# A change to a kernel

A Trainium2 kernel in Tile. Each change is traced through the code before it is run; then its result is given, and at the end why.

## The inputs

From the reference program:

~~~python
D_MODEL = 1024
BATCH = 1
SEQ = 256
DEPTH = 2
N_MIXERS = 2
N_RWKV_LAYERS = (DEPTH + 1) // 2
N_DSA_LAYERS = DEPTH // 2
N_META = 16
D_FF = 2816
NORM_EPS = 1e-6
HEAD_DIM = 64
ROPE_DIM = HEAD_DIM // 4
ROPE_THETA = 500000.0
RWKV_HEADS = D_MODEL // HEAD_DIM
D_DECAY_LORA = 64
D_AAA_LORA = 64
D_GATE_LORA = 160
RWKV_LN_EPS = 64e-5
ATT_HEADS = D_MODEL // HEAD_DIM
ATT_KV_HEADS = 4
ATT_GROUP = ATT_HEADS // ATT_KV_HEADS
IDX_HEADS = 8
IDX_DIM = 64
TOPK_MAX = 256
Q_BLOCK = 128
ATT_Q_W = ATT_HEADS * HEAD_DIM
ATT_KV_W = ATT_KV_HEADS * HEAD_DIM
IDX_Q_W = IDX_HEADS * IDX_DIM
ATT_SPLITS = (ATT_Q_W, ATT_Q_W + ATT_KV_W, ATT_Q_W + 2 * ATT_KV_W,
              ATT_Q_W + 2 * ATT_KV_W + IDX_Q_W, ATT_Q_W + 2 * ATT_KV_W + IDX_Q_W + IDX_DIM)
ATT_IN_W = ATT_Q_W + 2 * ATT_KV_W + IDX_Q_W + IDX_DIM + IDX_HEADS
DEPTH_2 = 1
RET_HEADS = 4
RET_DV = D_MODEL // RET_HEADS
RET_DK = RET_DV // 2
RET_CHUNK = 128
SC_WIDTH = D_MODEL
CONV_WIDTH = 3
NSA_DH = 64
WINDOW = 512
def setup_inputs(seed=0):
    out = dict(first_inputs(seed))
    for name, value in second_inputs(seed + 1).items():
        if name != "x":
            out[name + "_2"] = value
    return out
def setup_inputs(seed=0):
    import zlib
    import numpy as np
    out = dict(_drawn_inputs(seed))
    spreads = {}
    factors = {'rk_w1': 2.879,
     'rk_w2': 3.019,
     'rk_k_k': 2.696,
     'at_q_g': 8.0,
     'at_k_g': 8.0,
     'attn_norm_w_2': 3.171,
     'ret_norm_w_2': 39.097,
     'nsa_cmp_pos_2': 200.0,
     'ffn_norm_w_2': 15.925,
     'final_norm_w_2': 20.354,
     'nsa_cmp_w1_2': 3.472,
     'nsa_cmp_w2_2': 3.124}
    for name, (base, spread) in spreads.items():
        noise = np.random.default_rng([zlib.crc32(name.encode()), seed]).standard_normal(out[name].shape)
        drawn = base * np.exp(spread * noise) if base else spread * noise
        out[name] = __import__('jax').numpy.asarray(drawn.astype(out[name].dtype))
    for name, factor in factors.items():
        out[name] = (out[name] * factor).astype(out[name].dtype)
    return out
~~~

## The kernel

This version passes the check below. Parts that the changes do not touch are left out, as marked.

~~~python
import math
from contextlib import ExitStack
import numpy as np
import concourse.bass as bass
import concourse.bacc as bacc
import concourse.tile as tile
from concourse import mybir
F32 = mybir.dt.float32
F32R = mybir.dt.float32r
I32 = mybir.dt.int32
AF = mybir.ActivationFunctionType
OP = mybir.AluOpType
AX = mybir.AxisListType
PSUM = bass.MemoryType.PSUM
D = 1024
T = 272
S = 256
M0 = 16
FF = 2816
KC = 8
NEG = -1e30
CDEC = math.exp(-0.5)
def constants():
# ... lines 24 to 28 left out
    hsel = np.zeros((128, 4, 32), f)
    back = np.zeros((128, 4, 128), f)
# ... lines 31 to 60 left out
    ed = np.concatenate([np.tile(np.eye(64), (1, 2)), np.zeros((64, 128))], 0)
    out["c_dsa"] = np.concatenate([np.tile(c64, (2, 1)), np.tile(s64, (2, 1)), r128, dup, ca, cb, ed], 1).astype(f)
    theta = 10000.0 ** (-np.linspace(0.0, 1.0, 64))
    ang = np.arange(S)[:, None] * theta[None, :]
    cr = np.tile(np.cos(ang).T, (2, 1)); sr = np.tile(np.sin(ang).T, (2, 1))
# ... lines 66 to 84 left out
class Program:
    BT = 16
    HT = 8
    def __init__(self, nc, n_blocks, debug=()):
# ... lines 89 to 93 left out
        dt = lambda n, s, kind="ExternalInput": nc.dram_tensor(n, s, F32, kind=kind).ap()
# ... lines 95 to 104 left out
        scratch = lambda n, s: nc.dram_tensor(n, s, F32, kind="Internal").ap()
        self.d_blk, self.d_blk4 = scratch("blk", (128, 1024)), scratch("blk4", (16, 256))
        self.d_inv, self.d_inv4 = scratch("inv", (2, 128, 1024)), scratch("inv4", (16, 256))
    VECS = (
# ... lines 109 to 113 left out
    def n_vecs(self):
        n = 0
        for name, c in self.VECS:
            self.vec_names[name] = n
            n += c
        return n
    def v(self, name, c=0, rows=slice(0, 128)):
        i = self.vec_names[name] + c
        return self.vecs[rows, i:i + 1]
    def open_stream(self):
        self.cur = None
        self.pos = self.rot = self.fetched = 0
        self.blocks = {}
        self.q = self.nc.sync
        self.turn = self.on_pool = 0
    def load(self, n=1):
        for _ in range(n):
            b = self.fetched
            if b >= self.d_w.shape[0]:
                return
            self.fetched += 1
            raw = self.p_raw.tile([128, self.BT * 128], F32, name="raw", tag="raw", bufs=self.RAW)
            w = self.HT * 128 if b == 0 else self.BT * 128
            for o in range(0, self.BT * 128, w):
                self.q.dma_start(out=raw[:, o:o + w], in_=self.d_w[b, :, o:o + w])
            self.blocks[b] = raw
    def half(self, specs):
# ... lines 141 to 152 left out
        hi = self.p_spl.tile([128, self.HT, 128], F32R, name="whi", tag="whi", bufs=self.SPL)
        lo = self.p_spl.tile([128, self.HT, 128], F32R, name="wlo", tag="wlo", bufs=self.SPL)
# ... lines 155 to 163 left out
    def mm3(self, p, w, i, x, first, last):
        hi, lo = w
        nc = self.nc
        nc.tensor.matmul(p, hi[:, i], x[0], start=first, stop=False)
        nc.tensor.matmul(p, hi[:, i], x[1], start=False, stop=False)
        nc.tensor.matmul(p, lo[:, i], x[0], start=False, stop=last)
    def ps(self, name="mm"):
        return self.p_ps.tile([128, 512], F32, name="ps_" + name, tag=name, bufs={"mm": 4, "ax": 3, "po": 1}[name])
    def gemm(self, specs, X, N):
        p = self.ps()
        w = self.half(specs)
        for k in range(len(specs)):
            self.mm3(p[:, :N], w, k, X[k], k == 0, k == len(specs) - 1)
        return p[:, :N]
    def col(self, name, lead, m, n=KC, k0=0, cols=None, rows=None):
        cols = cols if cols is not None else (m * 128, 128)
        if rows is not None:
            return [(name, lead, rows[k], cols) for k in range(n)]
        return [(name, lead, ((k0 + k) * 128, 128), cols) for k in range(n)]
    def t(self, shape=None, dt=F32, bufs=None, name="t"):
        shape = shape or [128, T]
        return self.p_tmp.tile(shape, dt, name=name, tag="t", bufs=bufs or self.TMP)
    def lab(self, n):
        pass
    def dump(self, name, ap):
        if name in self.debug:
            shape = tuple(ap.shape)
            d = self.nc.dram_tensor("dbg_" + name, shape, F32, kind="ExternalOutput").ap()
            self.nc.sync.dma_start(out=d, in_=ap)
            self.dumps.append("dbg_" + name)
    def rsqrt(self, ms, y, t):
        v = self.nc.vector
        v.tensor_scalar(t.bitcast(I32), ms.bitcast(I32), 1, None, op0=OP.arith_shift_right)
        v.tensor_scalar(y.bitcast(I32), t.bitcast(I32), -1, 0x5F3759DF, op0=OP.mult, op1=OP.add)
        for _ in range(3):
            v.tensor_mul(t, y, y)
            v.scalar_tensor_tensor(t, t, -0.5, ms, op0=OP.mult, op1=OP.mult)
            v.scalar_tensor_tensor(y, t, 1.5, y, op0=OP.add, op1=OP.mult)
    def split_x(self, hi, lo, src, scale=1.0):
        nc = self.nc
        nc.scalar.activation(hi, src, AF.Copy, scale=scale)
        if isinstance(scale, float) and scale == 1.0:
            nc.vector.tensor_sub(lo, src, hi.bitcast(F32))
        else:
            nc.vector.scalar_tensor_tensor(lo, src, scale, hi.bitcast(F32), op0=OP.mult, op1=OP.subtract)
    def x_tiles(self):
        X = []
        self.xt = []
        for i in range(2):
            hi = self.p_x.tile([128, 4, T], F32R, name=f"xh{i}", tag=f"xh{i}")
            lo = self.p_x.tile([128, 4, T], F32R, name=f"xl{i}", tag=f"xl{i}")
            self.xt += [hi, lo]
            for c in range(4):
                X.append((hi[:, c], lo[:, c]))
        return X
    def rsqrt_pool(self, ms, y, t):
        g = self.nc.gpsimd
        g.tensor_scalar(y.bitcast(I32), ms.bitcast(I32), -0.5, 1597463007.0, op0=OP.mult, op1=OP.add)
        for _ in range(3):
            g.tensor_mul(t, y, y)
            g.tensor_mul(t, t, ms)
            g.tensor_scalar(t, t, -0.5, 1.5, op0=OP.mult, op1=OP.add)
            g.tensor_mul(y, y, t)
    def sumsq(self, t0, copy=True, act=False):
        nc = self.nc
        A, G, PE = nc.scalar, nc.gpsimd, nc.tensor
# ... lines 230 to 244 left out
        p = self.ps("ax")
# ... lines 246 to 248 left out
        r = [self.p_x.tile([128, 4], F32, name=x, tag=x, bufs=2)[:, :nb] for x in ("rms", "rt", "rtm")]
# ... lines 250 to 252 left out
        p = self.ps("ax")
# ... lines 254 to 264 left out
        y = self.p_x.tile([128, T], F32, name="rstd", tag="rstd", bufs=1)[:, :n]
        A.activation(y, p[:, :n], AF.Copy)
        return y
    def norm_x(self, g, t0, act=False):
        n = T - t0
        X = [(a[:, :n], b[:, :n]) for a, b in self.x_tiles()]
        for c in range(KC):
            self.split_x(X[c][0], X[c][1], self.h[c][:, t0:], self.v(g, c))
        return X, self.sumsq(t0, act=act)
    def ffn(self, layer, idx, g, t0=0):
        nc = self.nc
        n = T - t0
        with ExitStack() as es:
            P = es.enter_context(self.tc.tile_pool(name="ffn", bufs=1))
            X, rstd = self.norm_x(g, t0, (layer, idx) == (0, 0))
            H = []
            for j in range(22):
# ... lines 282 to 288 left out
                hh = P.tile([128, n], F32R, name=f"hh{j}")
                hl = P.tile([128, n], F32R, name=f"hl{j}")
# ... lines 291 to 304 left out
    def rwkv(self):
        nc, tc = self.nc, self.tc
        V, A, G, PE = nc.vector, nc.scalar, nc.gpsimd, nc.tensor
        es = ExitStack()
        P0 = es.enter_context(tc.tile_pool(name="rk0", bufs=1))
        half = lambda name: [P0.tile([128, 4, T], F32, name=f"{name}{i}", tag=f"{name}{i}") for i in range(2)]
        sig, aa, kk, kr = (half(x) for x in ("sig", "aa", "kk", "kr"))
        sg, sgb = P0.tile([128, T], F32, name="sg"), P0.tile([128, T], F32, name="sgb")
        cw = P0.tile([128, 528], F32, name="c_wkv")
# ... lines 314 to 316 left out
        omx = P0.tile([128, 48], F32, name="omx")
# ... lines 318 to 320 left out
        hb = P0.tile([128, 32], F32, name="hb")
# ... lines 322 to 324 left out
        hn = [P0.tile([128, 320], F32, name=f"hn{c}", tag=f"hv{c}") for c in range(KC)]
        rstd = self.sumsq(0, False, True)
# ... lines 327 to 329 left out
        def mixed(i, c):
            x = self.t(name="xm")
            V.scalar_tensor_tensor(x, dh[c], self.v(f"mix{i}", c), hn[c][:, 1:T + 1], op0=OP.mult, op1=OP.add)
            return x
        def head_rsqrt(squares, op, a, b):
            blk = [(o, min(o, T - 128)) for o in range(0, T, 128)]
            ps = self.ps("ax")
# ... lines 337 to 344 left out
            ps = self.ps("ax")
# ... lines 346 to 351 left out
        def mixed_x(i, tag):
            X = self.x_tiles()
            tmp = [P0.tile([128, 4, T], F32, name="xm", tag=f"{tag}{hf}") for hf in range(2)]
# ... lines 355 to 367 left out
        with ExitStack() as e1:
            P1 = e1.enter_context(tc.tile_pool(name="rk1", bufs=1))
            sm = P1.tile([128, 4096], F32, name="sm")
# ... lines 371 to 375 left out
            for c in range(KC):
                d = P1.tile([128, T], F32, name=f"dh{c}")
                (G if c % 2 else V).tensor_sub(d, hn[c][:, :T], hn[c][:, 1:T + 1])
                dh.append(d)
            pl = self.ps("ax")
# ... lines 381 to 387 left out
            X = mixed_x(2, "rr")
            for m in range(8):
                for o, arr in ((0, sig), (64, aa)):
                    p = self.ps("ax")
# ... lines 392 to 394 left out
            p1, p2 = self.ps("po"), self.ps("mm")
# ... lines 396 to 403 left out
            for hf in range(2):
                cs = P0.tile([128, 4, T], F32, name="cs", tag=f"gg{hf}")
# ... lines 406 to 412 left out
        P2 = es.enter_context(tc.tile_pool(name="rk2", bufs=1))
        CH = [(c * 64, 64) for c in range(4)] + [(256, 16)]
        own = lambda par: slice(64 * par, 64 * par + 64)
        W, LK, PC, N, N4, AR = [], [], [], [], [], []
        lk4 = self.p_x.tile([128, 2, 4, 2, 16], F32, name="lk4", tag="rstd")
        LK4 = [lk4[:, hf] for hf in range(2)]
        gmb = gmask.rearrange("p (a s) -> p a s", a=2)
        for hf in range(2):
            self.lab(f"k{hf}")
            w = P2.tile([128, 4, 2, 2, T], F32, name=f"W{hf}", tag=f"W{hf}")
            lk = P2.tile([128, 4, 4, 2, 64], F32, name=f"LK{hf}")
            pc = P2.tile([128, 4, 4], F32, name=f"PC{hf}")
# ... lines 425 to 427 left out
            pi = P0.tile([128, 4, T], F32, name="pi", tag=f"rr{hf}")
# ... lines 429 to 433 left out
            SQ = []
            for q in range(4):
# ... lines 436 to 438 left out
                A.activation(pp(kk, m), p, AF.Copy, scale=self.v("k_k", m))
                sq = self.t(name="kk2")
                A.activation(sq, pp(kk, m), AF.Square)
                SQ.append(sq)
                f = self.t(name="kf")
                A.activation(f, pp(aa, m), AF.Identity, scale=hb[:, 16 + m:17 + m], bias=hb[:, 24 + m:25 + m])
# ... lines 445 to 452 left out
            for q in range(4):
                p = self.ps("ax")
                PE.matmul(p[:, :T], self.back[0:8, q], inv, start=True, stop=True)
                for par in range(2):
                    r = own(par)
# ... lines 458 to 462 left out
            n = P0.tile([128, 4, 256], F32, name=f"N{hf}", tag=f"kk{hf}")
            n4 = P2.tile([128, 4, 16], F32, name="Ne", tag=f"Ne{hf}")
# ... lines 465 to 467 left out
                p = self.ps("ax")
# ... lines 469 to 473 left out
            p = self.ps("ax")
# ... lines 475 to 478 left out
            for par in range(2):
                r = slice(64 * par, 64 * par + 16)
                V.tensor_mul(n4[r], p[r, 0:64].rearrange("p (q s) -> p q s", q=4), gmb[r, None, 0, 0:16].to_broadcast([16, 4, 16]))
            self.lab("dma")
# ... lines 483 to 496 left out
        nbt = self.p_raw.tile([128, 2, 32, 32], F32, name="nb", tag="raw", bufs=self.RAW)
# ... lines 498 to 516 left out
        X = mixed_x(0, "rr")
# ... lines 518 to 521 left out
        for hf in range(2):
            w, lk, lk4 = W[hf], LK[hf], LK4[hf]
            ar = P0.tile([128, 4, T], F32, name=f"AR{hf}", tag=f"sig{hf}")
# ... lines 525 to 532 left out
            for q in range(4):
                for par in range(2):
                    r, ro = own(par), own(1 - par)
                    p = self.ps("mm").rearrange("p (c a s) -> p c a s", c=4, a=2)
                    for c in range(4):
                        PE.matmul(p[:, c], lk[r, q, c].rearrange("p o s -> p (o s)"), w[r, q, par, :, c * 64:c * 64 + 64], start=True, stop=True)
                    V.tensor_mul(ar[r, q, 0:256].rearrange("p (c s) -> p c s", c=4), p[r, :, 1], gmb[r, None, 1].to_broadcast([64, 4, 64]))
                    o = w[ro, q, par, :, 0:256].rearrange("p a (c s) -> p c a s", c=4)
                    if par:
                        V.tensor_mul(o, p[ro], gmb[ro, None].to_broadcast([64, 4, 2, 64]))
                    else:
                        A.activation(o, p[ro], AF.Copy)
                        G.tensor_mul(o, o, gmb[ro, None].to_broadcast([64, 4, 2, 64]))
            p4 = [self.ps("mm")[:, 0:128].rearrange("p (q a s) -> p q a s", q=4, a=2) for _ in range(2)]
            for par in range(2):
                for q in range(4):
                    for o in range(2):
                        PE.matmul(p4[par][64 * o:64 * o + 16, q], lk4[own(par), q, o], w[own(par), q, par, :, 256:], start=True, stop=True)
                r, ro = (slice(64 * o, 64 * o + 16) for o in (par, 1 - par))
                V.tensor_mul(ar[r, :, 256:], p4[par][r, :, 1], gmb[r, None, 1, 0:16].to_broadcast([16, 4, 16]))
                V.tensor_mul(w[ro, :, par, :, 256:], p4[par][ro], gmb[ro, None, :, 0:16].to_broadcast([16, 4, 2, 16]))
        self.lab("invback")
        XI, TI = [], []
        for hf in range(2):
            xi = P0.tile([128, 4, 256], F32, name=f"X{hf}", tag=f"aa{hf}")
            xe = P2.tile([128, 4, 16], F32, name="Xe", tag=f"Ne{hf}")
            ti = P0.tile([128, 4, 4, 2, 32], F32, name=f"T{hf}", tag=f"kr{hf}")
# ... lines 560 to 573 left out
        X = mixed_x(3, "gg")
        self.lab("v")
        vv = [P0.tile([128, 320], F32, name=f"vv{m}", tag=f"hv{m}") for m in range(8)]
# ... lines 577 to 582 left out
        gw = self.p_raw.tile([128, 1280], F32, name="gw", tag="raw", bufs=self.RAW)
        nc.sync.dma_start(out=gw, in_=self.d_small[:, 4096:5376])
        gg = half("gg")
        def bonus(hf):
            self.lab("bonus")
            for m in range(4 * hf, 4 * hf + 4):
                p = self.ps("po")
                PE.matmul(p[:, :T], self.bones, pp(rr, m), start=True, stop=True)
                V.tensor_mul(pp(rr, m), vv[m][:, :T], p[:, :T])
        def gate(hf):
            self.lab("g2")
            for m in range(4 * hf, 4 * hf + 4):
                p = self.ps("po")
                r = slice(32 * (m % 4), 32 * (m % 4) + 32)
                PE.matmul(p[:, :T], gw[:, m * 128:(m + 1) * 128], sg, start=True, stop=False)
                PE.matmul(p[:, :T], gw[r, 1024 + m // 4 * 128:1024 + m // 4 * 128 + 128], sgb[r], start=False, stop=True)
                V.scalar_tensor_tensor(pp(rr, m), pp(rr, m), self.v("lnx_b", m), p[:, :T], op0=OP.add, op1=OP.mult)
                A.activation(pp(gg, m), p[:, :T], AF.Copy, scale=self.v("lnx_g", m))
        self.lab("bkt")
        for hf in range(2):
            for q in range(4):
                l4 = LK[hf][:, q].rearrange("p c o s -> p c (o s)")
                p = self.ps("ax")
# ... lines 606 to 608 left out
        vt = self.p_raw.tile([128, 4, 2, 4, 64], F32, name="vt", tag="raw", bufs=self.RAW)
        vt4 = [self.t([128, 4, 64], name="vt4") for _ in range(2)]
        VT = [[vt[:, c, hf] for hf in range(2)] for c in range(4)] + [vt4]
        def values(hf):
            self.lab("vt")
            for c in range(5):
                p = self.ps("ax")
                for q in range(4):
                    for par in range(2):
                        PE.matmul(p[own(1 - par), q * 64:(q + 1) * 64], vv[hf * 4 + q][:, c * 64:c * 64 + 64],
                                  centre[:, 64 * par:64 * par + 64], start=True, stop=True)
                A.activation(VT[c][hf], p[:, 0:256].rearrange("p (q i) -> p q i", q=4), AF.Copy)
        def blocks(hf):
            self.lab("l64")
            n, xi, ti = N[hf], XI[hf][0], TI[hf]
            z = self.p_x.tile([128, 4, 4, 64], F32, name="z", tag=f"xl{hf}")
            G.memset(z, 0.0)
            for q2 in range(2):
                pz = self.ps("ax")[:, 0:512].rearrange("p (q c r s) -> p q c r s", q=2, c=4, r=2)
                qs = slice(2 * q2, 2 * q2 + 2)
                for q in range(2):
                    for c in range(4):
                        PE.matmul(pz[0:32, q, c], n[:, 2 * q2 + q, c * 64 + 32:c * 64 + 64], ti[:, 2 * q2 + q, c], start=True, stop=True)
                A.copy(z[32:64, qs, :, 0:32], pz[0:32, :, :, 0])
                V.tensor_copy(z[96:128, qs, :, 32:64], pz[0:32, :, :, 1])
            px = self.ps("ax")[:, 0:512].rearrange("p (q c s) -> p q c s", q=4, c=4)
            for q in range(4):
                for c in range(4):
                    PE.matmul(px[0:64, q, c], z[:, q, c], xi[:, q, c * 64 + 32:c * 64 + 64], start=True, stop=True)
            for par in range(2):
                (A.copy, V.tensor_copy)[par](xi[64 * par:64 * par + 32, :, 0:256].rearrange("p q (c s) -> p q c s", c=4)[:, :, :, 32:64],
                                             px[32 * par:32 * par + 32])
        mvs, uvs = {}, {}
        def states(hf):
            mvs[hf] = P0.tile([128, 2, 4, 2, 64], F32, name="mv", tag=f"kk{hf}")
            uvs[hf] = P0.tile([128, 2, 4, 2, 64], F32, name="uv", tag=f"kr{hf}")
            for par in range(2):
                G.memset(mvs[hf][own(par), 0, :, par], 0.0)
        qi = lambda p: p[:, 0:256].rearrange("p (q i) -> p q i", q=4)
        YP, MS = {}, {}
        def chunk(c, hf):
            self.lab("scan")
            t0, cl = CH[c]
            tag = ("mm", "ax")[hf]
            w, bk, ar, (xi, xe), pc = W[hf], LK[hf].rearrange("p q c o s -> p q (c o s)"), AR[hf], XI[hf], PC[hf]
            mv, nxt, uv = mvs[hf][:, c % 2], mvs[hf][:, 1 - c % 2], uvs[hf][:, c % 2]
            tt = slice(t0, t0 + cl)
            last = c == 4
            for par in range(2):
                ro = own(1 - par)
                V.tensor_copy(mv[ro, :, par], VT[c][hf][ro])
                G.tensor_copy(uv[ro, :, par], VT[c][hf][ro])
            p = self.ps(tag)
            for q in range(4):
                for par in range(2):
                    PE.matmul(p[64 * par:64 * par + cl, q * 64:(q + 1) * 64], w[:, q, par, 0, tt], mv[:, q, par], start=True, stop=True)
            rh = self.t([128, 256], name="rh")
            if last:
                for par in range(2):
                    r = slice(64 * par, 64 * par + cl)
                    A.activation(rh[r], p[r, 0:256], AF.Copy)
            else:
                A.activation(rh, p[:, 0:256], AF.Copy)
            p = self.ps(tag)
            for q in range(4):
                for par in range(2):
                    r = slice(64 * par, 64 * par + cl)
                    PE.matmul(p[r, q * 64:(q + 1) * 64], (xe[r, q] if last else xi[r, q, tt]), rh[r, q * 64:(q + 1) * 64], start=True, stop=True)
            for par in range(2):
                r = slice(64 * par, 64 * par + cl)
                (V.tensor_copy if par else A.copy)(uv[r, :, par], qi(p)[r])
            if not last:
                p = self.ps(tag)
                for q in range(4):
                    for par in range(2):
                        PE.matmul(p[own(par), q * 64:(q + 1) * 64], bk[:, q, c * 128 + 64 * par:c * 128 + 64 * par + 64],
                                  uv[:, q, par], start=True, stop=True)
                for par in range(2):
                    r = own(par)
                    pcb = pc[r, :, c:c + 1].to_broadcast([64, 4, 64])
                    if c == 0:
                        V.tensor_mul(nxt[r, :, par], qi(p)[r], pcb)
                    else:
                        V.tensor_add(nxt[r, :, par], qi(p)[r], mv[r, :, par])
                        V.tensor_mul(nxt[r, :, par], nxt[r, :, par], pcb)
            p = self.ps(tag)
            for q in range(4):
                for par in range(2):
                    rc = slice(64 * par, 64 * par + cl)
                    o = p[own(par), q * cl:(q + 1) * cl]
                    PE.matmul(o, mv[:, q, par], w[:, q, par, 1, tt], start=True, stop=False)
                    PE.matmul(o, uv[rc, q, par], ar[rc, q, tt], start=False, stop=True)
            YP[c, hf] = p[:, 0:4 * cl].rearrange("p (q s) -> p q s", q=4)
        def squares(c, hf):
            self.lab("gn")
            t0, cl = CH[c]
            if c in (0, 3):
                MS[hf] = self.t(name="ms")
            p = YP[c, hf]
            sq = self.t([128, 4, cl], name="y2")
            A.activation(sq, p, AF.Square)
            g = gg[hf][:, :, t0:t0 + cl]
            V.tensor_mul(g, p, g)
            p = self.ps(("mm", "ax")[hf])
            for q in range(4):
                PE.matmul(p[0:8, 0:cl], self.hsel[:, q, 0:8], sq[:, q], start=q == 0, stop=q == 3)
            o = t0 - (192 if c > 2 else 0)
            V.tensor_scalar(MS[hf][0:8, o:o + cl], p[0:8, 0:cl], 1.0 / 64, 64e-5, op0=OP.mult, op1=OP.add)
        def normed(t0, n, hf):
            self.lab("gn2")
            y, t = (self.t(name="nr")[0:8, :n] for _ in range(2))
            self.rsqrt(MS[hf][0:8, :n], y, t)
            k = 4 if n <= 128 else 2
            for q in range(0, 4, k):
                p = self.ps("po")
                for i in range(k):
                    PE.matmul(p[:, i * n:(i + 1) * n], self.back[0:8, q + i], y, start=True, stop=True)
                at = lambda x: x[:, q:q + k, t0:t0 + n]
                g = at(gg[hf])
                V.tensor_mul(g, g, p[:, 0:k * n].rearrange("p (q s) -> p q s", q=k))
                (V if q else G).tensor_add(g, g, at(rr[hf]))
                self.split_x(at(xt[2 * hf]), at(xt[2 * hf + 1]), g)
        def way_out(hf):
            self.lab("wo")
            for m in range(0, 8, 2):
                w = self.half([x for i in range(2) for x in self.col("rk_w_o", 0, m + i, n=4, k0=4 * hf)])
                for i in range(2):
                    p = self.ps()[:, :T]
                    for k in range(4):
                        self.mm3(p, w, 4 * i + k, X[4 * hf + k], k == 0, k == 3)
                    V.tensor_add(self.h[m + i], self.h[m + i], p)
        values(0)
        blocks(0)
        states(0)
        chunk(0, 0)
        values(1)
        bonus(0)
        chunk(1, 0)
        blocks(1)
        states(1)
        X = self.x_tiles()
        xt = self.xt
        gate(0)
        chunk(2, 0)
        squares(0, 0)
        chunk(0, 1)
        squares(1, 0)
        chunk(3, 0)
        squares(2, 0)
        normed(0, 192, 0)
        chunk(1, 1)
        bonus(1)
        chunk(4, 0)
        squares(3, 0)
        squares(4, 0)
        gate(1)
        normed(192, 80, 0)
        chunk(2, 1)
        squares(0, 1)
        squares(1, 1)
        chunk(3, 1)
        squares(2, 1)
        normed(0, 192, 1)
        chunk(4, 1)
        squares(3, 1)
        squares(4, 1)
        normed(192, 80, 1)
        way_out(0)
        way_out(1)
        es.close()
    def dsa(self):
        nc, tc = self.nc, self.tc
        V, A, G, PE = nc.vector, nc.scalar, nc.gpsimd, nc.tensor
        es = ExitStack()
        P = es.enter_context(tc.tile_pool(name="dsa", bufs=1))
        ck = P.tile([128, 1344], F32, name="c_dsa")
# ... lines 785 to 788 left out
        for g in ("q_g", "k_g"):
            tab[g] = (P.tile([128, T], F32, name="C" + g), P.tile([128, 128], F32, name="R" + g))
            V.tensor_scalar(tab[g][0], C, self.v(g), None, op0=OP.mult)
            V.tensor_scalar(tab[g][1], R, self.v(g), None, op0=OP.mult)
        X, rstd = self.norm_x("g11", 0)
        XQ = [(a[:, M0:], b[:, M0:]) for a, b in X]
        rq = rstd[:, M0:]
        NK = (144, 272)
        def rope(out, x, rmat, cos, sin, n, tag="ax"):
            p = self.ps(tag)
            PE.matmul(p[:, :n], rmat, x, start=True, stop=True)
            t1, t2 = self.t(name="r1")[:, :n], self.t(name="r2")[:, :n]
            G.tensor_mul(t1, x, cos)
            V.tensor_mul(t2, p[:, :n], sin)
            (V if tag == "ax" else G).tensor_add(out, t1, t2)
        qi = [P.tile([128, S], F32, name=f"qi{m}") for m in range(4)]
        kiw = P.tile([128, T], F32, name="kiw")
        p = self.gemm(self.col("at_w_in", 0, 0, cols=(2048, 72)), X, T)
        V.tensor_mul(kiw, p, rstd)
        ki = P.tile([128, T], F32, name="ki")
        pa, pb = self.ps("ax"), self.ps("ax")
# ... lines 810 to 815 left out
        wi = P.tile([128, 2, 8], F32, name="wi")
        p = self.ps("ax")
# ... lines 818 to 825 left out
        sc = [P.tile([128, NK[c]], F32, name=f"sc{c}") for c in range(2)]
        for hd in range(8):
            r = slice(64 * (hd % 2), 64 * (hd % 2) + 64)
            for c in range(2):
                p = self.ps("ax")
                PE.matmul(p[:, :NK[c]], qi[hd // 2][r, c * 128:(c + 1) * 128], ki[r, :NK[c]], start=True, stop=True)
                rl = self.t(name="rl")[:, :NK[c]]
                A.activation(rl, p[:, :NK[c]], AF.Relu)
                V.scalar_tensor_tensor(sc[c], rl, wi[:, c, hd:hd + 1], cau[c] if hd == 0 else sc[c], op0=OP.mult, op1=OP.add)
        self.on_pool = 0.5
        kr = [P.tile([128, T], F32, name=f"kr{m}") for m in range(2)]
        vt = [P.tile([w, 256], F32, name=f"vt{i}") for i, w in enumerate((16, 128, 128))]
        ps = self.ps("ax")
        for m in range(2):
            p = self.gemm(self.col("at_w_in", 0, 0, cols=(1024 + 128 * m, 128)), X, T)
            x = P.tile([128, T], F32, name=f"ks{m}")
            V.tensor_mul(x, p, rstd)
            sq = self.t(name="k2")
            A.activation(sq, x, AF.Square)
            PE.matmul(ps[0:4, :T], self.hsel[:, m, 0:4], sq, start=m == 0, stop=m == 1)
            rope(kr[m], x, tab["k_g"][1], tab["k_g"][0], Sn, T)
        ms, iv = self.t(name="ms")[0:4], self.t(name="iv")[0:4]
        V.tensor_scalar(ms, ps[0:4, :T], 1.0 / 64, 1e-6, op0=OP.mult, op1=OP.add)
        self.rsqrt(ms, iv, self.t(name="rs")[0:4])
        for m in range(2):
            p = self.ps("ax")
            PE.matmul(p[:, :T], self.back[0:4, m], iv, start=True, stop=True)
            V.tensor_mul(kr[m], kr[m], p[:, :T])
        for m in range(2):
            p = self.gemm(self.col("at_w_in", 0, 0, cols=(1280 + 128 * m, 128)), X, T)
            x = self.t(name="vs")
            V.tensor_mul(x, p, rstd)
            for i, (o, w) in enumerate(((0, 16), (16, 128), (144, 128))):
                p2 = self.ps("ax")
# ... lines 860 to 862 left out
        qr = [P.tile([128, S], F32, name=f"qr{t}") for t in range(8)]
        heads = [(8 * (t // 4) + t % 4, 8 * (t // 4) + 4 + t % 4) for t in range(8)]
        feats = [tuple(range(a * 64, a * 64 + 64)) + tuple(range(b * 64, b * 64 + 64)) for a, b in heads]
        vm = P.tile([128, 256], F32, name="vm")
# ... lines 867 to 869 left out
        p0s = [P.tile([128, 4, 32], F32, name=f"p0{i}") for i in range(2)]
        for i in range(2):
            G.memset(p0s[i], 0.0)
        def query(t, pq, tag):
            p = self.gemm(self.col("at_w_in", 0, 0, cols=feats[t]), XQ, S)
            x = self.t(name="qs")[:, :S]
            V.tensor_mul(x, p, rq)
            sq = self.t(name="q2")[:, :S]
            A.activation(sq, x, AF.Square)
            for c in range(2):
                PE.matmul(pq[:, c * 8 + 2 * (t % 4):c * 8 + 2 * (t % 4) + 2], sq[:, c * 128:(c + 1) * 128], self.hsel[:, 0, 0:2],
                          start=True, stop=True)
            rope(qr[t], x, tab["q_g"][1], tab["q_g"][0][:, M0:], Sn[:, M0:], S, tag)
        def scales(m, pq):
            qs = P.tile([128, 2, 16], F32, name=f"qsc{m}")
            q1, q2 = P.tile([128, 16], F32, name=f"qa{m}"), P.tile([128, 16], F32, name=f"qb{m}")
            V.tensor_scalar(q1, pq[:, 0:16], 1.0, 64e-6, op0=OP.mult, op1=OP.add)
            self.rsqrt_pool(q1, qs[:, 0], q2)
            G.tensor_scalar(qs[:, 1], qs[:, 0], -1.0, None, op0=OP.mult)
            return qs
        OH = [(P.tile([128, 4, S], F32R, name=f"oh{m}"), P.tile([128, 4, S], F32R, name=f"ol{m}")) for m in range(2)]
        def weights(it, qs, m, c, hf):
            r = slice(64 * hf, 64 * hf + 64)
            nk = NK[c]
            E = P.tile([128, 4, T], F32, name="e", tag="e", bufs=2)[:, :, :nk]
            x1 = P.tile([128, 4, 4], F32, name="x1", tag="x1", bufs=2)
            for q in range(4):
                col = c * 8 + 2 * q + hf
                p = self.ps("ax")
# ... lines 899 to 908 left out
        def values(E, p0, m, c, hf, po):
            r = slice(64 * hf, 64 * hf + 64)
            g = 2 * m + hf
            p = self.ps("ax")
            PE.transpose(p[:, 0:128], p0.rearrange("p q n -> p (q n)"), self.eye_f)
            pt = P.tile([128, 512], F32, name="pt", tag="pt", bufs=3)
            V.tensor_mul(pt.rearrange("p (q t) -> p q t", q=4), p[:, None, 0:128].to_broadcast([128, 4, 128]),
                         self.own4[:, :, None].to_broadcast([128, 4, 128]))
            PE.matmul(po[r], vm[:, g * 64:g * 64 + 64], pt, start=True, stop=False)
            for b in range(1 + c):
                p = self.ps("ax")
                for q in range(4):
                    PE.transpose(p[:, q * 128:(q + 1) * 128], E[:, q, 16 + 128 * b:144 + 128 * b], self.eye_f)
                pt = P.tile([128, 512], F32, name="pt", tag="pt", bufs=3)
                (V.tensor_copy if b else A.copy)(pt, p)
                PE.matmul(po[r], vt[1 + b][:, g * 64:g * 64 + 64], pt, start=False, stop=b == c)
            if hf:
                oh, ol = (x[:, :, c * 128:(c + 1) * 128] for x in OH[m])
                po4 = po.rearrange("p (q t) -> p q t", q=4)
                A.activation(oh, po4, AF.Copy)
                V.tensor_sub(ol, po4, oh.bitcast(F32))
        def way_out(m, j):
            w = self.half([x for i in range(2) for x in self.col("at_w_o", 0, j + i, n=4, rows=feats[4 * m:4 * m + 4])])
            for i in range(2):
                p = self.ps()[:, :S]
                for k in range(4):
                    self.mm3(p, w, 4 * i + k, (OH[m][0][:, k], OH[m][1][:, k]), k == 0, k == 3)
                V.tensor_add(self.h[j + i][:, M0:], self.h[j + i][:, M0:], p)
        units = [(m, c, hf) for m in range(2) for c in range(2) for hf in range(2)]
        ahead = po = None
        pq = self.ps("po")
        for t in range(4):
# ... lines 941 to 944 left out
        for c in range(2):
            self.dump(f"sc{c}", sc[c])
            m8 = P.tile([128, 8], F32, name=f"m8{c}")
# ... lines 948 to 950 left out
            b = P.tile([128, NK[c]], F32, name=f"mb{c}")
# ... lines 952 to 961 left out
                    po = self.ps("po")
# ... lines 963 to 973 left out
    def mixer(self):
        nc, tc = self.nc, self.tc
        V, A, G, PE = nc.vector, nc.scalar, nc.gpsimd, nc.tensor
        es = ExitStack()
        P = es.enter_context(tc.tile_pool(name="mix", bufs=1))
        X, rstd = self.norm_x("attn2", M0)
        zin = lambda o: self.gemm(self.col("w_in_2", 0, 0, cols=o if len(o) > 2 else o), X, S)
        O_RQ, O_RK, O_RV, O_RG, O_SB, O_SC, O_SX, O_NQ, O_KV, O_NG, O_MG = np.cumsum(
            [0, 512, 512, 1024, 1024, 1024, 1024, 1024, 1024, 1536, 48]).tolist()
        kc = P.tile([128, 4, 16], F32, name="kc")
        vc = P.tile([128, 4, 64], F32, name="vc")
        cn = P.tile([128, 418], F32, name="c_nsa")
# ... lines 986 to 1012 left out
        cpos = P.tile([128, 32], F32, name="cpos")
        nc.sync.dma_start(out=cpos, in_=self.d_cpos)
        for kv in range(2):
            w1 = []
            for i in range(2):
                w = P.tile([128, 8, 256], F32, name="cw1", tag=(("yh", "yl"), ("on", "mg"))[kv][i])
                nc.sync.dma_start(out=w, in_=self.d_cmp1[kv, :, 2048 * i:2048 * i + 2048].rearrange("p (k m) -> p k m", m=256))
                w1 += [w[:, k] for k in range(8)]
            cat = [P.tile([128, 2, S], F32, name="cat", tag="e", bufs=self.EB) for _ in range(2)]
# ... lines 1022 to 1028 left out
            rhs = [P.tile([128, 8, 62], F32, name="crhs", tag="e", bufs=self.EB) for _ in range(2)]
# ... lines 1030 to 1036 left out
            gl = P.tile([128, 2, 4, 32], F32, name="gl", tag="gl", bufs=2)
            V.memset(gl, 0.0)
            for hm in range(2):
                p = self.ps("ax")
# ... lines 1041 to 1054 left out
            p = self.ps("ax")
# ... lines 1056 to 1060 left out
            else:
                g4 = [P.tile([128, 4, 128], F32, name="g4", tag="e", bufs=self.EB) for _ in range(2)]
# ... lines 1063 to 1071 left out
        nq = [P2.tile([128, S], F32, name=f"nq{t}") for t in range(8)]
        heads = [(8 * (t // 4) + t % 4, 8 * (t // 4) + 4 + t % 4) for t in range(8)]
        ksw = [P2.tile([128, 2, S], F32, name=f"ksw{m}") for m in range(2)]
# ... lines 1075 to 1078 left out
        vsw = [[P2.tile([128, 256], F32, name=f"vsw{b}{c}") for c in range(2)] for b in range(2)]
# ... lines 1080 to 1084 left out
        A.activation(gs, gs, AF.Tanh, scale=0.5)
        V.tensor_scalar(gs, gs, 0.5, 0.5, op0=OP.mult, op1=OP.add)
        gt = P2.tile([128, 2, 48], F32, name="gt")
        p = self.ps("ax")
# ... lines 1089 to 1096 left out
        ON = []
        p0s = [P.tile([128, 4, 32], F32, name=f"p0{i}") for i in range(2)]
        for i in range(2):
            V.memset(p0s[i], 0.0)
        OH = [(P.tile([128, 4, S], F32R, name=f"oh{m}"), P.tile([128, 4, S], F32R, name=f"ol{m}")) for m in range(2)]
        def weights(it, m, c, hf):
# ... lines 1103 to 1105 left out
            x1 = P.tile([128, 3, 3, 4], F32, name="x1", tag="x1", bufs=2)
            E = []
            for q in range(4):
                p = self.ps("ax")
                p2 = p[:, 0:2 * nk].rearrange("p (b k) -> p b k", b=2)
                PE.matmul(p2, nq[m * 4 + q][r, c * 128:(c + 1) * 128], ksw[m][r, :, 0:nk], start=True, stop=True)
                e = P.tile([128, 2, S], F32, name="e", tag="e", bufs=self.EB)[:, :, 0:nk]
# ... lines 1113 to 1118 left out
            p = self.ps("ax")
            for q in range(4):
                PE.matmul(p[:, q * 16:q * 16 + 16], nq[m * 4 + q][r, c * 128:(c + 1) * 128], kc[r, g], start=True, stop=True)
            s1 = P.tile([128, 4, 16], F32, name="s1", tag="s1", bufs=2)
# ... lines 1123 to 1137 left out
        def values(E, p0, m, c, hf, po):
            r = slice(64 * hf, 64 * hf + 64)
            g = 2 * m + hf
            first = True
            for b in range(2):
                for kb in range(c + 1):
                    p = self.ps("ax")
                    for q in range(4):
                        PE.transpose(p[:, q * 128:(q + 1) * 128], E[q][:, b, kb * 128:(kb + 1) * 128], self.eye_f)
                    pt = P.tile([128, 512], F32, name="pt", tag="pt", bufs=3)
                    (A.copy if (b + kb) % 2 else V.tensor_copy)(pt, p)
                    PE.matmul(po[r], vsw[b][kb][:, g * 64:g * 64 + 64], pt, start=first, stop=False)
                    first = False
            p = self.ps("ax")
            PE.transpose(p[:, 0:128], p0.rearrange("p q n -> p (q n)"), self.eye_f)
            pt0 = P.tile([128, 4, 128], F32, name="pt0", tag="pt", bufs=3)
            V.tensor_mul(pt0, p[:, None, 0:128].to_broadcast([128, 4, 128]), own[:, :, None].to_broadcast([128, 4, 128]))
            PE.matmul(po[r], vc[:, g], pt0.rearrange("p q t -> p (q t)"), start=False, stop=True)
            if hf:
                oh, ol = (x[:, :, c * 128:(c + 1) * 128] for x in OH[m])
                po4 = po.rearrange("p (q t) -> p q t", q=4)
                A.activation(oh, po4, AF.Copy)
                V.tensor_sub(ol, po4, oh.bitcast(F32))
        units = [(m, c, hf) for m in range(2) for c in range(2) for hf in range(2)]
        ahead = None
        po = None
# ... lines 1164 to 1168 left out
                    po = self.ps("po")
# ... lines 1170 to 1174 left out
        cr = P.tile([128, 1664], F32, name="c_ret")
# ... lines 1176 to 1179 left out
        for b, o in ((0, O_RQ), (1, O_RK)):
            for h in range(4):
# ... lines 1182 to 1187 left out
                y = P.tile([128, S], F32, name=f"rqk{b}{h}")
# ... lines 1189 to 1192 left out
        rv = [[P.tile([128, 512], F32, name=f"rv{j}{c}") for c in range(2)] for j in range(2)]
        for j in range(2):
            tok_gemm(O_RV + 512 * j, 512, rv[j])
        ONR = []
        mv = P.tile([128, 8, 2], F32, name="rmv")
        ont = P.tile([128, 8, 256], F32, name="on", tag="on")
        for h in range(4):
# ... lines 1200 to 1210 left out
            for c in range(2):
                p = self.ps("mm")
                bs = P.tile([128, 6], F32, name="bs", tag="bs", bufs=4)
# ... lines 1214 to 1221 left out
        va, iv, tv = (P.tile([128, 8], F32, name=x) for x in ("rva", "riv", "rtv"))
# ... lines 1223 to 1227 left out
        ysh = P.tile([128, 8, S], F32R, name="ysh", tag="yh")
        ysl = P.tile([128, 8, S], F32R, name="ysl", tag="yl")
        YS = [(ysh[:, m], ysl[:, m]) for m in range(8)]
# ... lines 1231 to 1247 left out
        mgt = P.tile([128, 8, S], F32, name="mg", tag="mg")
        mg = [mgt[:, m] for m in range(8)]
        nrows = [tuple(h * 64 + d for h in heads[t] for d in range(64)) for t in range(8)]
        def way_out(b, name, Y, rows=None):
            for m in range(8):
                pg = zin((O_MG + 1024 * b + 128 * m, 128))
                z = self.t(name="gz")[:, :S]
                V.tensor_mul(z, pg, rstd)
                A.activation(z, z, AF.Tanh, scale=0.5)
                py = self.gemm(self.col(name, 0, m, rows=rows), Y, S)
                if b == 1:
                    V.scalar_tensor_tensor(mg[m], z, 1.0, py, op0=OP.add, op1=OP.mult)
                else:
                    V.scalar_tensor_tensor(z, z, 1.0, py, op0=OP.add, op1=OP.mult)
                    G.tensor_add(mg[m], mg[m], z)
        way_out(1, "w_sc_out_2", YS)
        yrh = P.tile([128, 8, S], F32R, name="yrh", tag="yh")
        yrl = P.tile([128, 8, S], F32R, name="yrl", tag="yl")
        YR = [(yrh[:, m], yrl[:, m]) for m in range(8)]
# ... lines 1267 to 1284 left out
        MX = [(a[:, :S], b[:, :S]) for a, b in self.x_tiles()]
# ... lines 1286 to 1291 left out
    def conv_ffn(self):
        nc = self.nc
        V, A, G, PE = nc.vector, nc.scalar, nc.gpsimd, nc.tensor
        with ExitStack() as es:
            P = es.enter_context(self.tc.tile_pool(name="cff", bufs=1))
            X, rstd = self.norm_x("ffn2", M0)
            acc = [self.ps() for _ in range(4)]
            H = []
            for j in range(22):
# ... lines 1301 to 1312 left out
                hh = P.tile([128, S], F32R, name="hh", tag="hh", bufs=4)
                hl = P.tile([128, S], F32R, name="hl", tag="hl", bufs=4)
# ... lines 1315 to 1323 left out
    def gemm_ax(self, specs, X, N):
        self.rot = (self.rot + 1) % 4
        p = self.ps("po" if self.rot == 3 else "ax")
        w = self.half(specs)
        for k in range(len(specs)):
            self.mm3(p[:, :N], w, k, X[k], k == 0, k == len(specs) - 1)
        return p[:, :N]
    def down(self, acc, H, j):
        PE = self.nc.tensor
        w = self.half([("w_ffn_down_2", 0, (j * 128, 128), (m * 128, 128)) for m in range(8)])
        for m in range(8):
            a = acc[m // 2][:, (m % 2) * 256:(m % 2) * 256 + 256]
            hi, lo = w[0][:, m], w[1][:, m]
            f = j == 0 and m % 2 == 0
            PE.matmul(a, hi, H[j][0], start=f, stop=False, skip_group_check=True)
            PE.matmul(a, hi, H[j][1], start=False, stop=False, skip_group_check=True)
            PE.matmul(a, lo, H[j][0], start=False, stop=j == 21, skip_group_check=True)
    RAW, SPL, TMP, EB = 3, 3, 10, 8
    def build(self, upto=99):
        nc = self.nc
        with tile.TileContext(nc, schedule_with_timeline_sim=True) as tc, ExitStack() as es:
            self.tc = tc
            P = lambda name, **k: es.enter_context(tc.tile_pool(name=name, bufs=1, **k))
# ... lines 1347 to 1349 left out
            self.vecs = pc.tile([128, nv], F32, name="vecs")
            h = pc.tile([128, KC, T], F32, name="h")
            self.h = [h[:, c] for c in range(KC)]
            res = pc.tile([128, 1156], F32, name="res")
# ... lines 1354 to 1378 left out
    def arrays(self, inp):
# ... lines 1380 to 1399 left out
        vec.update(q_g=np.tile(f["at_q_g"][0], 2), k_g=np.tile(f["at_k_g"][0], 2), attn2=f["attn_norm_w_2"][0],
# ... lines 1401 to 1421 left out
N_BLOCKS = 260
def kernel(**inputs):
    from concourse.bass_utils import run_bass_kernel_spmd
    nc = bacc.Bacc("TRN2", target_bir_lowering=False, num_devices=1)
    prog = Program(nc, N_BLOCKS).build()
    r = run_bass_kernel_spmd(nc, [prog.arrays(inputs)], core_ids=[0])
    o = np.asarray(r.results[0]["out_t"])
    return np.ascontiguousarray(o.transpose(2, 1, 0).reshape(1, S, D))
~~~

## The check

Each version is built for the chip and then run in the instruction-level simulator with its race detector on. The run must end, and the outputs must be finite and agree with the reference within bounds. A version can fail by a data race, a semaphore race, a deadlock, NaN or inf, wrong values, a read of memory that it has not written, or a refusal by the build. The simulator fills memory that was never written with NaN and refuses most reads of bytes that still belong to an earlier tile. Tile gives a tile its slot at its first write; tiles of one tag take their slots in the order in which the code first writes them, while other ready work may be reordered; a deadlock over slots is found when the kernel is built.

## Change 1, to the kernel above

~~~diff
--- before.py
+++ after.py
@@ -592,7 +592,7 @@
         def gate(hf):
             self.lab("g2")
             for m in range(4 * hf, 4 * hf + 4):
-                p = self.ps("po")
+                p = self.ps(("ax", "po")[m % 2])
                 r = slice(32 * (m % 4), 32 * (m % 4) + 32)
                 PE.matmul(p[:, :T], gw[:, m * 128:(m + 1) * 128], sg, start=True, stop=False)
                 PE.matmul(p[:, :T], gw[r, 1024 + m // 4 * 128:1024 + m // 4 * 128 + 128], sgb[r], start=False, stop=True)
@@ -645,7 +645,8 @@
             for par in range(2):
                 G.memset(mvs[hf][own(par), 0, :, par], 0.0)
         qi = lambda p: p[:, 0:256].rearrange("p (q i) -> p q i", q=4)
-        YP, MS = {}, {}
+        YP = {}
+        msq = self.p_x.tile([128, T], F32, name="msq", tag="rstd")
         def chunk(c, hf):
             self.lab("scan")
             t0, cl = CH[c]
@@ -656,7 +657,7 @@
             last = c == 4
             for par in range(2):
                 ro = own(1 - par)
-                V.tensor_copy(mv[ro, :, par], VT[c][hf][ro])
+                A.copy(mv[ro, :, par], VT[c][hf][ro])
                 G.tensor_copy(uv[ro, :, par], VT[c][hf][ro])
             p = self.ps(tag)
             for q in range(4):
@@ -702,27 +703,25 @@
         def squares(c, hf):
             self.lab("gn")
             t0, cl = CH[c]
-            if c in (0, 3):
-                MS[hf] = self.t(name="ms")
-            p = YP[c, hf]
+            p, r = YP[c, hf], slice(32 * hf, 32 * hf + 8)
             sq = self.t([128, 4, cl], name="y2")
             A.activation(sq, p, AF.Square)
             g = gg[hf][:, :, t0:t0 + cl]
             V.tensor_mul(g, p, g)
             p = self.ps(("mm", "ax")[hf])
             for q in range(4):
-                PE.matmul(p[0:8, 0:cl], self.hsel[:, q, 0:8], sq[:, q], start=q == 0, stop=q == 3)
-            o = t0 - (192 if c > 2 else 0)
-            V.tensor_scalar(MS[hf][0:8, o:o + cl], p[0:8, 0:cl], 1.0 / 64, 64e-5, op0=OP.mult, op1=OP.add)
+                PE.matmul(p[r, 0:cl], self.hsel[:, q, 0:8], sq[:, q], start=q == 0, stop=q == 3)
+            V.tensor_scalar(msq[r, t0:t0 + cl], p[r, 0:cl], 1.0 / 64, 64e-5, op0=OP.mult, op1=OP.add)
         def normed(t0, n, hf):
             self.lab("gn2")
-            y, t = (self.t(name="nr")[0:8, :n] for _ in range(2))
-            self.rsqrt(MS[hf][0:8, :n], y, t)
+            r = slice(32 * hf, 32 * hf + 8)
+            y, t = (self.t(name="nr")[r, :n] for _ in range(2))
+            self.rsqrt(msq[r, t0:t0 + n], y, t)
             k = 4 if n <= 128 else 2
             for q in range(0, 4, k):
                 p = self.ps("po")
                 for i in range(k):
-                    PE.matmul(p[:, i * n:(i + 1) * n], self.back[0:8, q + i], y, start=True, stop=True)
+                    PE.matmul(p[:, i * n:(i + 1) * n], self.back[r, q + i], y, start=True, stop=True)
                 at = lambda x: x[:, q:q + k, t0:t0 + n]
                 g = at(gg[hf])
                 V.tensor_mul(g, g, p[:, 0:k * n].rearrange("p (q s) -> p q s", q=k))
@@ -739,33 +738,33 @@
                     V.tensor_add(self.h[m + i], self.h[m + i], p)
         values(0)
         blocks(0)
+        values(1)
         states(0)
         chunk(0, 0)
-        values(1)
+        blocks(1)
         bonus(0)
-        chunk(1, 0)
-        blocks(1)
         states(1)
         X = self.x_tiles()
         xt = self.xt
+        chunk(1, 0)
         gate(0)
+        bonus(1)
+        chunk(0, 1)
         chunk(2, 0)
         squares(0, 0)
-        chunk(0, 1)
         squares(1, 0)
+        gate(1)
+        chunk(1, 1)
         chunk(3, 0)
         squares(2, 0)
+        squares(0, 1)
         normed(0, 192, 0)
-        chunk(1, 1)
-        bonus(1)
+        chunk(2, 1)
+        squares(1, 1)
         chunk(4, 0)
         squares(3, 0)
         squares(4, 0)
-        gate(1)
         normed(192, 80, 0)
-        chunk(2, 1)
-        squares(0, 1)
-        squares(1, 1)
         chunk(3, 1)
         squares(2, 1)
         normed(0, 192, 1)
~~~

### Trace

1. The hunks, in order.
   - `gate`: `p` alternates between PSUM tags "ax" (even m) and "po" (odd m).
   - `MS` goes. `msq`, [128, T] fp32, comes from `p_x` under tag "rstd".
   - `chunk`: the copy into `mv[ro, :, par]` moves from VectorE to ScalarE.
   - `squares`: output rows become `r = slice(32 * hf, 32 * hf + 8)`, and the result lands in `msq[r, t0:t0 + cl]`.
   - `normed`: `y`, `t`, `msq` and `self.back` are all taken at rows `r`.
   - The call list is reordered: `values(1)`, `blocks(1)`, `bonus(1)`, `gate(1)`, `chunk(0,1)` and others move earlier.

2. `gate` tags. For hf=0, m=0,1,2,3 gives ax, po, ax, po; for hf=1, m=4..7 gives the same. Each tile is [128, 512] fp32, which is one bank. The readers are V (`scalar_tensor_tensor`) and A (`activation`), both allowed on PSUM. Both read the same bank, which would collide if simultaneous. They are accesses to one tile, and Tile serializes two engines on a tile's bank. Closed.

3. Is the "rstd" slot free for `msq`? The "rstd" tag of `p_x` is printed with `bufs=1`, and `lk4` used the same tag. `lk4` is 2*4*2*16 = 256 floats; `msq` is 272, the same as the `rstd` tile, so the slot does not grow. The last printed read of `lk4` is `PE.matmul(p4[par]..., lk4[own(par), q, o], ...)`, before "invback". `chunk` uses `LK`, not `LK4`. The first write of `msq` is in `squares(0, 0)`, far later. The next "rstd" tile is written in `dsa` through `norm_x`, after `normed(192, 80, 1)`, the last reader of `msq`. `way_out` allocates nothing under that tag, so no cycle arises.

4. Are all bytes of `msq` written before being read? For hf=0, r is 0:8. `squares` c=0,1,2 write columns 0:64, 64:128, 128:192; `normed(0, 192, 0)` follows `squares(2,0)`. c=3 writes 192:256 and c=4 writes 256:272; `normed(192, 80, 0)` reads 192:272 after `squares(4,0)`. For hf=1, r is 32:40, and `squares(0,1)`, `(1,1)`, `(2,1)` precede `normed(0,192,1)`, with `(3,1)`, `(4,1)` before the last call. The old offset `o = t0 - 192` is gone on both the writing and the reading side. Closed.

5. Legality at rows 32:40. `PE.matmul(p[r, 0:cl], self.hsel[:, q, 0:8], sq[:, q], ...)` has K=128, M=8 and output starting at partition 32. The Trainium skill's TensorE page allows start partitions 0/32/64/96 for column and row tiles. The four accumulating matmuls use the same columns and quadrant, with start at q=0. `V.tensor_scalar(msq[r,...], p[r,...])` keeps the rows aligned. In `rsqrt` all of `ms`, `y`, `t` start at 32, so two-input VectorE instructions read one quadrant. The broadcast matmul has lhsT `self.back[r, q + i]` and rhs `y`, both from partition 32 with K=8. Within each `po` tile of `normed` all its matmuls use one row tile, so no two row tiles share that bank at once. Closed.

6. What does `self.back` hold at rows 32:40? Its allocation is `np.zeros((128, 4, 128), f)`, so the bytes exist and would be zero unless filled. Every other printed use is `back[0:8, q]` or `back[0:4, m]`. The fill lines are in `constants`, left out. If rows 32:40 stayed zero, the half hf=1 would lose its normalized term and the values would be wrong. If the table is repeated per 32 rows, as its 128-row shape permits, the result is exact. The printed lines do not establish either. This stays an open residue, not a finding.

7. `A.copy(mv[ro, :, par], VT[c][hf][ro])`: both are SBUF views of [64, 4, 64], fp32. For c=4, `VT[4][hf]` is `vt4[hf]`, written in `values(hf)`. The other half of `mv`, `own(par)` rows, comes from the memset at c=0 or from `nxt` in the preceding chunk. Distinct rows, and the following matmul reads `mv[:, q, par]` with a Tile dependency. Closed.

8. Reordered data flow. `states(0)` reuses tags kk0/kr0 held by `N[0]`, `TI[0]`; `blocks(0)`, the last printed reader, comes first. `states(1)` comes after `blocks(1)`. `chunk(0,0)` needs `blocks(0)`, `values(0)` and `states(0)`: all earlier. `chunk(0,1)` comes after `states(1)`. The chunk order within each half stays 0,1,2,3,4, so the mv buffers alternate correctly. `x_tiles()` comes after both z tiles (xl0, xl1) are written and read in `blocks`.

9. The gate result. `bonus(0)` precedes `gate(0)` and `bonus(1)` precedes `gate(1)`, so `rr` is multiplied first. `gate(0)` precedes `squares(0,0)`; `gate(1)` precedes `squares(0,1)`, so `gg` exists before `V.tensor_mul(g, p, g)`. Closed.

10. Could the "mm" slots (4) run out? Half 0 holds `YP` tiles. After `chunk(0,0)` and `chunk(1,0)`, two are held. `chunk(2,0)` passes its transient tiles through the two remaining slots, each freed by its last reader, then holds a third. `squares(0,0)` takes the fourth, and `YP[0,0]` is released without waiting on anything later. `squares(1,0)` leaves one held. `chunk(3,0)` makes two, `squares(2,0)` one, `chunk(4,0)` two. Never full with only waiting tiles.

11. The "ax" slots (3). `gate(0)` runs with none held. `chunk(0,1)` leaves one. `gate(1)` takes two tiles in turn. `chunk(1,1)` uses two slots for transients and leaves two held. `squares(0,1)` uses the third and frees `YP[0,1]`. `chunk(2,1)` starts with one held, ends with two; `squares(1,1)` frees one. `chunk(3,1)` ends with two; `squares(2,1)` frees one. `chunk(4,1)` ends with two, and the last `squares` calls fit. The middle trip `chunk(2,1)` needs `nxt` from `chunk(1,1)`, already complete in code order. The tag "po" has one slot, and every user releases it before the next first write: no user waits on a later "po" tile.

12. Temporary slots (10). `vt4[0]` and `vt4[1]` are first written in `values(0)` and `values(1)`, now adjacent, and held to `chunk(4,0)` and `chunk(4,1)`. The two long-held `MS` tiles per half are gone, so eight slots serve `rh`, `y2` and the two `nr`. Pressure falls. In the raw tag, `gw` and `vt` keep their first-write order, and `gate(1)` lets `gw` go earlier.

13. Weighing. Slots, lifetimes, write-before-read and operand placement all close on printed lines. The riskiest new access is `self.back[r, q + i]` at rows 32:40; its placement is legal and its storage spans 128 rows, while its contents rest on unprinted constants. If anything fails, it should be finite wrong values in half 1. No printed line shows a fault, so a pass is the forecast.

Verdict before the run: it passes the check (chance of passing: 74 in 100).

### Result

The version passed the check.

## Why change 1 passed

A near version read memory that it had not written, or went out of bounds:

~~~text
RuntimeError: Attempt to read data for sbuf tensor ms_4945 (id: 541) accessed memory that's potentially conflicting with
  - y2_4796 (line 185, 
~~~

From that version to this one:

~~~diff
--- before.py
+++ after.py
@@ -646,5 +646,6 @@
                 G.memset(mvs[hf][own(par), 0, :, par], 0.0)
         qi = lambda p: p[:, 0:256].rearrange("p (q i) -> p q i", q=4)
-        YP, MS = {}, {}
+        YP = {}
+        msq = self.p_x.tile([128, T], F32, name="msq", tag="rstd")
         def chunk(c, hf):
             self.lab("scan")
@@ -703,7 +704,5 @@
             self.lab("gn")
             t0, cl = CH[c]
-            if c in (0, 3):
-                MS[hf] = self.t(name="ms")
-            p = YP[c, hf]
+            p, r = YP[c, hf], slice(32 * hf, 32 * hf + 8)
             sq = self.t([128, 4, cl], name="y2")
             A.activation(sq, p, AF.Square)
@@ -712,16 +711,16 @@
             p = self.ps(("mm", "ax")[hf])
             for q in range(4):
-                PE.matmul(p[0:8, 0:cl], self.hsel[:, q, 0:8], sq[:, q], start=q == 0, stop=q == 3)
-            o = t0 - (192 if c > 2 else 0)
-            V.tensor_scalar(MS[hf][0:8, o:o + cl], p[0:8, 0:cl], 1.0 / 64, 64e-5, op0=OP.mult, op1=OP.add)
+                PE.matmul(p[r, 0:cl], self.hsel[:, q, 0:8], sq[:, q], start=q == 0, stop=q == 3)
+            V.tensor_scalar(msq[r, t0:t0 + cl], p[r, 0:cl], 1.0 / 64, 64e-5, op0=OP.mult, op1=OP.add)
         def normed(t0, n, hf):
             self.lab("gn2")
-            y, t = (self.t(name="nr")[0:8, :n] for _ in range(2))
-            self.rsqrt(MS[hf][0:8, :n], y, t)
+            r = slice(32 * hf, 32 * hf + 8)
+            y, t = (self.t(name="nr")[r, :n] for _ in range(2))
+            self.rsqrt(msq[r, t0:t0 + n], y, t)
             k = 4 if n <= 128 else 2
             for q in range(0, 4, k):
                 p = self.ps("po")
                 for i in range(k):
-                    PE.matmul(p[:, i * n:(i + 1) * n], self.back[0:8, q + i], y, start=True, stop=True)
+                    PE.matmul(p[:, i * n:(i + 1) * n], self.back[r, q + i], y, start=True, stop=True)
                 at = lambda x: x[:, q:q + k, t0:t0 + n]
                 g = at(gg[hf])
@@ -742,34 +741,34 @@
         values(1)
         states(0)
+        chunk(0, 0)
         blocks(1)
+        bonus(0)
         states(1)
-        chunk(0, 0)
         X = self.x_tiles()
         xt = self.xt
-        bonus(0)
+        chunk(1, 0)
+        gate(0)
+        bonus(1)
         chunk(0, 1)
-        gate(0)
-        chunk(1, 0)
-        bonus(1)
-        chunk(1, 1)
-        gate(1)
         chunk(2, 0)
         squares(0, 0)
         squares(1, 0)
+        gate(1)
+        chunk(1, 1)
+        chunk(3, 0)
+        squares(2, 0)
         squares(0, 1)
+        normed(0, 192, 0)
         chunk(2, 1)
-        squares(2, 0)
-        chunk(3, 0)
         squares(1, 1)
+        chunk(4, 0)
         squares(3, 0)
-        chunk(4, 0)
-        normed(0, 192, 0)
         squares(4, 0)
+        normed(192, 80, 0)
         chunk(3, 1)
         squares(2, 1)
-        normed(192, 80, 0)
+        normed(0, 192, 1)
         chunk(4, 1)
         squares(3, 1)
-        normed(0, 192, 1)
         squares(4, 1)
         normed(192, 80, 1)
~~~

The easiest place to break was the handover of mean squares from `squares` to `normed`. Here `msq` is one tile addressed by absolute columns: `squares` writes `msq[r, t0:t0 + cl]` and `normed` reads `msq[r, t0:t0 + n]`. For each half, c=0, 1, 2 fill 0:192 before `normed(0, 192, hf)`, and c=3, 4 fill 192:272 before `normed(192, 80, hf)`.

The near version called `squares(3, 0)` before `normed(0, 192, 0)`. At c=3 `MS[hf] = self.t(name="ms")` rebound the name to a fresh tile of tag "t". With `o = t0 - 192`, only columns 0:64 had been written, yet `normed` read 0:192. Columns 64:192 still held an earlier tile's bytes, matching the message's `ms_4945` against `y2_4796`. The message does not say which half; likely hf=0, though `squares(3, 1)` also preceded `normed(0, 192, 1)`.

The kernel before change 1 contains the same rebinding. It was protected by order: each `normed(0, 192, hf)` ran before `squares(3, hf)`. The new version restores that order and drops the rebinding; either repair alone was not run. The deciding rule, a refused read of bytes still belonging to an earlier tile, comes from the stated check and the message.

On a chip. No chip run of this version is shown, and a pass in the simulator leaves that open.

The trace in hindsight. The forecast was right. Step 4 decided it: it listed the columns written before each `normed` and noted the same absolute indices on both sides. It did not mention that the old dictionary was rebound at c=3, the hazard the near version met. Two statements in it are loose, though neither changes a conclusion. Step 3 says that the next "rstd" tile is written in `dsa`, but `ffn` also calls `norm_x` and the call order in `build` is left out; wherever that tile comes, it is traced after `rwkv` has read `msq`. Step 12 calls `values(0)` and `values(1)` adjacent, but `blocks(0)` stands between them; it takes no tile of tag "t", so only the first writes under that tag are adjacent. Step 6 rested on left-out `constants`: whether `self.back` rows 32:40 carry the needed pattern; the pass settles that for the simulator, since half 1 came out within bounds. The slot counts in steps 10 and 11 hold when replayed.

To carry over. When reordering calls that share a tile through a Python dictionary entry, check that no call rebinds the entry between the writes and the read meant for the earlier tile, and compare written columns with read columns for each binding.
